# A change to a kernel

A Trainium2 kernel in Tile. Each change is traced through the code before it is run; then its result is given, and at the end why.

## The inputs

From the reference program:

~~~python
D_MODEL = 1024
BATCH = 1
SEQ = 2048
DEPTH = 2
N_MIXERS = 2
N_GLA = (DEPTH + 1) // N_MIXERS
N_RWKV = DEPTH // N_MIXERS
GLA_HEADS = 4
GLA_KEY_WIDTH = D_MODEL // 2
GLA_VAL_WIDTH = D_MODEL
GLA_DK = GLA_KEY_WIDTH // GLA_HEADS
GLA_DV = GLA_VAL_WIDTH // GLA_HEADS
GLA_GATE_RANK = 16
GLA_GATE_NORMALIZER = 16.0
GLA_CHUNK = 64
GLA_IN = 2 * GLA_KEY_WIDTH + 2 * GLA_VAL_WIDTH + GLA_GATE_RANK
RWKV_HEAD = 64
RWKV_WIDTH = D_MODEL
RWKV_HEADS = RWKV_WIDTH // RWKV_HEAD
RWKV_DECAY_RANK = 64
RWKV_ICLR_RANK = 64
RWKV_IN = 4 * RWKV_WIDTH + RWKV_DECAY_RANK + RWKV_ICLR_RANK
RMS_EPS = 1e-6
GN_EPS = 64e-5
kernel_name = "hybrid_gla_rwkv7_interleaved"
_first_inputs = setup_inputs
_narrow_inputs = setup_inputs
~~~

The reference program's inputs, by name, type and shape:

~~~text
x: float32 [1, 2048, 1024]
gla_pre_norm: float32 [1, 1024]
gla_w_in: float32 [1, 1024, 3088]
gla_w_alpha_up: float32 [1, 16, 512]
gla_b_alpha: float32 [1, 512]
gla_head_norm: float32 [1, 256]
gla_w_out: float32 [1, 1024, 1024]
gla_post_norm: float32 [1, 1024]
rwkv_pre_norm: float32 [1, 1024]
rwkv_w_in: float32 [1, 1024, 4224]
rwkv_mu: float32 [1, 4224]
rwkv_w0: float32 [1, 1024]
rwkv_w_decay_up: float32 [1, 64, 1024]
rwkv_a0: float32 [1, 1024]
rwkv_w_iclr_up: float32 [1, 64, 1024]
rwkv_k_k: float32 [1, 1024]
rwkv_k_a: float32 [1, 1024]
rwkv_r_k: float32 [1, 16, 64]
rwkv_ln_w: float32 [1, 1024]
rwkv_ln_b: float32 [1, 1024]
rwkv_w_out: float32 [1, 1024, 1024]
rwkv_post_norm: float32 [1, 1024]
~~~

## The kernel

This version passes the check below. Parts that the changes do not touch are left out, as marked.

~~~python
import math
from contextlib import ExitStack
import concourse.bass as bass
import concourse.tile as tile
from concourse import mybir
from concourse._compat import with_exitstack
F32 = mybir.dt.float32
F32R = mybir.dt.float32r
AF = mybir.ActivationFunctionType
ALU = mybir.AluOpType
PSUM = bass.MemoryType.PSUM
DRAM = bass.MemoryType.DRAM
P = 128
T = 2048
D = 1024
NK = D // P
HALF = 1024
NH = T // HALF
TB = 512
NTB = HALF // TB
C = 64
NC_ = TB // C
GH, GDK, GDV = 4, 128, 256
SC = 128
NS = TB // SC
NHP = 8
RMS_EPS = 1e-6
GN_EPS = 64e-5
KAPPA = math.exp(-0.5)
_INS = ["x", "gla_pre_norm", "gla_w_in", "gla_w_alpha_up", "gla_b_alpha", "gla_head_norm", "gla_w_out",
        "gla_post_norm", "rwkv_pre_norm", "rwkv_w_in", "rwkv_mu", "rwkv_w0", "rwkv_w_decay_up", "rwkv_a0",
        "rwkv_w_iclr_up", "rwkv_k_k", "rwkv_k_a", "rwkv_r_k", "rwkv_ln_w", "rwkv_ln_b", "rwkv_w_out",
        "rwkv_post_norm"]
_OUTS = [((1, T, D), "float32")]
class Trunk:
    def __init__(self, ctx, tc, ins, out):
        self.tc, self.nc, self.i, self.out = tc, tc.nc, ins, out
        self.sb = ctx.enter_context(tc.tile_pool(name="sb", bufs=1))
        self.pp = ctx.enter_context(tc.tile_pool(name="pp", bufs=1, space=PSUM))
        self.dr = ctx.enter_context(tc.tile_pool(name="dr", bufs=1, space=DRAM))
        self.n = 0
        self.last = {}
    BUFS = dict(R=4, ws=1, wh=2, wl=2, A=5, ra=3, ve=5, BK=5, bk=1, kx=2, rx=2, vx=2, sg=3, bv=3, ts=1, s=1, ce=1,
                a=1, kkx=1, sq=1, y=1, AD=1, L=1, Tl=1, TD=1, TT=1, pp=1, wt=1, T=1, wa=1, xw=1, xa=1, us=1,
                st=4, cs=4, s1=8)
    PB = dict(pj=2, tp=2, x=1, ch=2, y=1)
    def t(self, tag, *shape, dt=F32):
        self.n += 1
        return self.sb.tile([P, *shape], dt, tag=tag, name=f"{tag}_{self.n}", bufs=self.BUFS[tag])
    def const(self, name, shape, dt=F32):
        return self.sb.tile(shape, dt, tag=name, name=name, bufs=1)
    def ps(self, tag, shape):
        self.n += 1
        return self.pp.tile(shape, F32, tag=tag, name=f"ps_{tag}_{self.n}", bufs=self.PB[tag])
    def mm(self, out, lhsT, rhs, start=True, stop=True):
        return self.nc.tensor.matmul(out, lhsT, rhs, start=start, stop=stop)
    def order(self, key, ins):
        prev = self.last.get(key)
        if prev is not None:
            self.tc.add_manual_dep(ins.ins, prev.ins.name,
                                   mybir.DependencyInfo(mybir.DependencyClass.NoSync, mybir.DependencyReason.DATA),
                                   reason="accumulation groups of one bank")
        self.last[key] = ins
    def mm3(self, out, lh, ll, rh, rl, nk, lsel, rsel, key=None, first=True, last=True):
        n = 3 * nk
        j = 0
        for k in range(nk):
            for a, b in ((lh, rh), (lh, rl), (ll, rh)):
                ins = self.mm(out, lsel(a, k), rsel(b, k), start=first and j == 0, stop=last and j == n - 1)
                if key is not None:
                    self.order(key, ins)
                j += 1
    def blocksum(self, out, hi, lo):
        self.mm(out, self.bo, hi, stop=False)
        self.mm(out, self.bo, lo, start=False)
    def split(self, src, hi, lo, quick=False):
        g = self.nc.gpsimd
        if not quick:
            g.tensor_scalar(hi, src, 1.0, 0.0, op0=ALU.mult, op1=ALU.add)
            g.tensor_sub(lo, src, hi.bitcast(F32))
            return
        n = src.shape[-1] // 2
        for c in (slice(0, n), slice(n, 2 * n)):
            self.nc.scalar.copy(hi[:, c], src[:, c])
            self.nc.vector.tensor_sub(lo[:, c], src[:, c], hi[:, c].bitcast(F32))
    def wblock(self, src, a, b, quick=False):
        nc = self.nc
        w = a * b
        hi = self.t("wh", 1024, dt=F32R)
        lo = self.t("wl", 1024, dt=F32R)
        st = self.t("ws", 1024)[:, :w]
        nc.sync.dma_start(st.rearrange("p (k c) -> p k c", k=a), src.rearrange("(k p) c -> p k c", p=P))
        self.split(st, hi[:, :w], lo[:, :w], quick)
        return (hi[:, :w].rearrange("p (k c) -> p k c", k=a), lo[:, :w].rearrange("p (k c) -> p k c", k=a))
    def thrice(self, src, a, b):
# ... lines 96 to 99 left out
        raw = st[:, 896:].rearrange("p (k c) -> p k c", k=a)
# ... lines 101 to 103 left out
        for c in (0, 32, 64):
            nc.gpsimd.tensor_scalar(st[:, 0:w].rearrange("p (k c) -> p k c", k=a)[:, :, c:c + b], raw, 1.0, 0.0,
                                    op0=ALU.mult, op1=ALU.add)
        self.split(st[:, 0:w], hi[:, :w], lo[:, :w])
        return (hi[:, :w].rearrange("p (k c) -> p k c", k=a), lo[:, :w].rearrange("p (k c) -> p k c", k=a))
    def quarters(self, src, done):
        hi = self.t("R", NK, TB, dt=F32R)
        lo = self.t("R", NK, TB, dt=F32R)
        done.append((hi, lo))
        def one(m):
            st = self.t("ws", 2, TB)
            self.nc.sync.dma_start(st, src[2 * m * P:2 * (m + 1) * P, :].rearrange("(k p) c -> p k c", p=P))
            k = slice(2 * m, 2 * m + 2)
            self.nc.scalar.copy(hi[:, k, :], st)
            self.nc.vector.tensor_sub(lo[:, k, :], st, hi[:, k, :].bitcast(F32))
        return [lambda m=m: one(m) for m in range(4)]
    def setup(self):
        nc, i = self.nc, self.i
        g = nc.gpsimd
        nc.scalar.preload_act_table_set("natural_log_exp_and_others")
        ident = self.ident = self.const("ident", [P, P])
        g.memset(ident, 0.0)
        g.affine_select(out=ident, in_=ident, compare_op=ALU.not_equal, fill=1.0, base=0, pattern=[[-1, P]],
                        channel_multiplier=1)
        mk = self.mask = self.const("mask", [P, P])
        g.memset(mk, 1.0)
        for h in (0, 64):
            g.affine_select(out=mk[h:h + 64, 0:64], in_=mk[h:h + 64, 0:64], compare_op=ALU.is_gt, fill=0.0, base=0,
                            pattern=[[1, 64]], channel_multiplier=-1)
            g.affine_select(out=mk[h:h + 64, 64:128], in_=mk[h:h + 64, 64:128], compare_op=ALU.is_ge, fill=0.0,
                            base=0, pattern=[[1, 64]], channel_multiplier=-1)
        gm = self.gmask = self.t("AD", P)
        g.memset(gm, 1.0)
        g.affine_select(out=gm, in_=gm, compare_op=ALU.is_ge, fill=0.0, base=0, pattern=[[1, P]],
                        channel_multiplier=-1)
        bo = self.t("y", P)
        g.memset(bo, 0.0)
        g.memset(bo[0:64, 0:64], 1.0)
        g.memset(bo[64:128, 64:128], 1.0)
        self.bo = self.const("bo", [P, P], F32R)
        nc.vector.tensor_copy(self.bo, bo)
        cen = self.cen = self.const("cen", [P, P])
        g.memset(cen, 0.0)
        for h in (0, 64):
            g.tensor_scalar(cen[h:h + 64, h:h + 64], ident[h:h + 64, h:h + 64], 1.0, -1.0 / 64, op0=ALU.mult,
                            op1=ALU.add)
        m01 = self.m01 = self.const("m01", [P, 2])
        g.memset(m01, 0.0)
        for q in range(4):
            g.memset(m01[32 * q:32 * q + 32, q % 2:q % 2 + 1], 1.0)
        m4q = self.const("m4q", [P, 4, 4])
        m4 = self.m4 = self.const("m4", [P, 4])
        id32 = self.id32 = self.const("id32", [P, 32])
        X = mybir.AxisListType.X
        nc.vector.tensor_reduce(m4q, ident.rearrange("p (q r c) -> p q r c", q=4, r=4), axis=X, op=ALU.add)
        nc.vector.tensor_reduce(m4, m4q.rearrange("p q r -> p r q"), axis=X, op=ALU.add)
        nc.vector.tensor_reduce(id32, ident.rearrange("p (q j) -> p j q", q=4), axis=X, op=ALU.add)
        cc = self.cc = self.const("cc", [P, 6])
        for j, v in enumerate((1.0, 15 * math.log(2.0), GN_EPS, -0.5)):
            g.memset(cc[:, j:j + 1], v)
        self.one, self.c15, self.geps, self.nhalf = (cc[:, j:j + 1] for j in range(4))
        m5 = self.m520 = self.const("m520", [P, 520], mybir.dt.bfloat16)
        g.memset(m5, 1.0)
        g.memset(m5[:, 0:520:65], 0.0)
        rows = self.t("L", 1024)
# ... lines 169 to 174 left out
        for name, ap, nb in vecs:
            src = ap.rearrange("o h d -> o (h d)") if len(ap.shape) == 3 else ap
            nc.sync.dma_start(rows[r:r + nb, 0:P], src.rearrange("o (j p) -> (o j) p", p=P))
            pos[name] = (r, nb)
            r += nb
        tp = self.ps("tp", [P, 512])
        nc.tensor.transpose(tp[:, 0:tot], rows[0:tot, 0:P], ident[0:tot, 0:tot])
        prm = self.const("prm", [P, tot])
        nc.vector.tensor_copy(prm, tp[:, 0:tot])
        self.v = {n: prm[:, a:a + b] for n, (a, b) in pos.items()}
        neg = self.const("neg", [P, 33 + 24])
        self.v["omu"], self.v["nw0"], self.v["na0"], self.v["oka"] = (neg[:, 0:33], neg[:, 33:41], neg[:, 41:49],
                                                                       neg[:, 49:57])
        for dst, src, bias in (("omu", "mu", 1.0), ("nw0", "w0", 0.0), ("na0", "a0", 0.0), ("oka", "ka", 1.0)):
            nc.vector.tensor_scalar(self.v[dst], self.v[src], -1.0, bias, op0=ALU.mult, op1=ALU.add)
        self.uh = self.const("uh", [P, 2, P], F32R)
        self.Q = [self.t(t, GDV) for t in ("Tl", "TD", "TT", "wt")]
        for q in self.Q:
            g.memset(q, 0.0)
        self.S = self.const("S", [P, NHP, C])
        g.memset(self.S, 0.0)
        self.carr = self.const("carr", [P, 33])
        g.memset(self.carr, 0.0)
        self.x1 = [self.dr.tile([HALF, D], F32, tag=f"x1_{h}", name=f"x1_{h}", bufs=1) for h in range(NH)]
        self.h2 = [self.dr.tile([D, HALF], F32, tag=f"h2_{h}", name=f"h2_{h}", bufs=1) for h in range(NH)]
        self.raw = self.dr.tile([HALF, TB], F32, tag="raw", name="raw", bufs=1)
        self.ys = [[self.dr.tile([D, HALF], F32, tag=f"ys_{l}_{h}", name=f"ys_{l}_{h}", bufs=1) for h in range(NH)]
                   for l in range(2)]
    def rstd(self, ss, n):
        nc = self.nc
        w = ss.shape[1]
        u = self.t("s1", 8)
        nc.vector.tensor_scalar(u[:, 0:w], ss, 1.0 / n, RMS_EPS, op0=ALU.mult, op1=ALU.add)
        r = self.t("s1", 8)
        nc.gpsimd.tensor_tensor(r[:, 0:w], u[:, 0:w], self.nhalf.broadcast_to([P, w]), op=ALU.pow)
        return r[:, 0:w]
    def prenorm(self, src, gb, done):
        nc = self.nc
        hi = self.t("R", NK, TB, dt=F32R)
        lo = self.t("R", NK, TB, dt=F32R)
        done.append((hi, lo))
        n = 0
        for j in range(4):
            cols = slice(j * P, (j + 1) * P)
            xt = self.t(("bk", "L")[j % 2], D)
            nc.sync.dma_start(xt, src[cols, :])
            ss = self.t("s1", 8)
            nc.scalar.activation(lo[:, :, cols], xt.rearrange("p (k c) -> p k c", k=NK), AF.Square,
                                 accum_out=ss[:, 0:1])
            r = self.rstd(ss[:, 0:1], D)
            for kg in range(2):
                c2 = slice(kg * TB, (kg + 1) * TB)
                nc.vector.scalar_tensor_tensor(xt[:, c2], xt[:, c2], r, gb[kg], op0=ALU.mult, op1=ALU.mult)
            for kg in range(2):
                yield 0.2 + 0.1 * n
                tp = self.ps("tp", [P, 4, P])
                n += 1
                for k in range(4):
                    nc.tensor.transpose(tp[:, k, :], xt[:, (kg * 4 + k) * P:(kg * 4 + k + 1) * P], self.ident)
                o = hi[:, kg * 4:kg * 4 + 4, cols]
                nc.scalar.copy(o, tp)
                nc.vector.tensor_sub(lo[:, kg * 4:kg * 4 + 4, cols], tp, o.bitcast(F32))
    def acc(self, py, lh, ll, W):
        for k in range(NK):
            if k % 2 == 0:
                yield
            for m, (a, b) in enumerate(((lh, W[0]), (lh, W[1]), (ll, W[0]))):
                self.mm(py, a[:, k, :], b[:, k, :], start=k == 0 and m == 0, stop=k == NK - 1 and m == 2)
    def outfirst(self, take, W):
        for j in range(8):
            lh, ll = take()
            py = self.ps("pj", [P, TB])
            yield from self.acc(py, lh, ll, W)
            o = self.t(("kx", "rx")[j % 2], TB)
            self.nc.scalar.copy(o, py)
            self.nc.sync.dma_start(self.raw[j * P:(j + 1) * P, :], o)
    def outproj(self, take, W, g, res, dst, raw=None, g2=None, h2=None):
        nc = self.nc
        c2 = lambda ch: slice(ch * TB, (ch + 1) * TB)
        t = self.t("bk", D)
        nc.sync.dma_start(t, g[0].partition_broadcast(P))
        gb = [t[:, c2(ch)] for ch in range(2)]
        gb2 = [self.t("vx", TB) for _ in range(2)] if h2 is not None else ()
        for ch, t in enumerate(gb2):
            nc.sync.dma_start(t, g2[0, c2(ch)].partition_broadcast(P))
        def finish(half, j, py, ss):
            rows = slice(j * P, (j + 1) * P)
            xt = [self.t(("kx", "rx")[ch], TB) for ch in range(2)]
            for ch in range(2):
                nc.sync.dma_start(xt[ch], res[half][rows, c2(ch)])
            nc.vector.tensor_add(ss[:, 2:3], ss[:, 0:1], ss[:, 1:2])
            r = self.rstd(ss[:, 2:3], D)
            o = [self.t(("s", "ce")[ch], TB) for ch in range(2)]
            for ch in range(2):
                nc.vector.scalar_tensor_tensor(o[ch], py[ch], r, gb[ch], op0=ALU.mult, op1=ALU.mult)
                nc.gpsimd.tensor_tensor(xt[ch], xt[ch], o[ch], op=ALU.add)
                nc.sync.dma_start(dst[half][rows, c2(ch)], xt[ch])
            if h2 is None:
                return
            hs = [self.t(("sq", "a")[ch], TB) for ch in range(2)]
            for ch in range(2):
                nc.scalar.activation(hs[ch], xt[ch], AF.Square, accum_out=ss[:, 4 + ch:5 + ch])
            nc.vector.tensor_add(ss[:, 6:7], ss[:, 4:5], ss[:, 5:6])
            r = self.rstd(ss[:, 6:7], D)
            for ch in range(2):
                nc.vector.scalar_tensor_tensor(hs[ch], xt[ch], r, gb2[ch], op0=ALU.mult, op1=ALU.mult)
                tp = self.ps("ch", [P, 4, P])
                for k in range(4):
                    nc.tensor.transpose(tp[:, k, :], hs[ch][:, k * P:(k + 1) * P], self.ident)
                o = self.t("sg", 4, P)
                nc.scalar.copy(o, tp)
                nc.sync.dma_start(h2[half][c2(ch), rows].rearrange("(k p) t -> p k t", p=P), o)
        groups = [[(half, j)] for half in range(NH) for j in range(8)]
        groups[-2:] = [groups[-2] + groups[-1]]
        for grp in groups:
            py = {}
            ss = {j: self.t("s1", 8) for j in grp}
            lhs = {j: take() for j in grp}
            for ch in range(2):
                for j in grp:
                    if raw is not None and j[0] == 0 and ch == 0:
                        p = self.t("vx", TB)
                        nc.sync.dma_start(p, raw[j[1] * P:(j[1] + 1) * P, :])
                    else:
                        p = self.ps(("pj", "tp")[ch], [P, TB])
                        yield from self.acc(p, *lhs[j], W[ch])
                    nc.scalar.activation(self.t("kkx", TB), p, AF.Square, accum_out=ss[j][:, ch:ch + 1])
                    py[j, ch] = p
            for j in grp:
                finish(*j, (py[j, 0], py[j, 1]), ss[j])
            if h2 is not None and grp[0] == (0, 3):
                self.prefetch()
    def layer1out(self, x):
        i = self.i
        W, loaded = [], []
        blocks = [self.ys[0][half][:, j * P:(j + 1) * P] for half in range(NH) for j in range(8)]
# ... lines 311 to 319 left out
        def load():
            if blocks:
                loaded.append(self.wblock(blocks.pop(0), NK, P))
        def take():
            load()
            return loaded.pop(0)
# ... lines 326 to 328 left out
    def prefetch(self):
        self.first = [self.t("A", 2, TB) for _ in range(4)]
        for m, t in enumerate(self.first):
            self.nc.sync.dma_start(t, self.h2[0][2 * m * P:2 * (m + 1) * P, 0:TB].rearrange("(k p) c -> p k c", p=P))
    def sigmoid(self, o, src, bias=None):
        a = self.nc.scalar.activation
        if bias is None:
            a(o, src, AF.Exp, scale=-1.0)
        else:
            a(o, src, AF.Exp, scale=-1.0, bias=bias)
        a(o, o, AF.Ln, bias=self.one)
        a(o, o, AF.Exp, scale=-1.0)
    def gla(self):
# ... lines 342 to 352 left out
        blocks, loaded = [], []
        for half, h, tbs in units:
# ... lines 355 to 359 left out
        def load():
            if blocks:
                b = blocks.pop(0)
                loaded.append(self.wblock(*b, quick=True) if b[2] > 16 else self.thrice(*b))
        def take():
            load()
            return loaded.pop(0)
        self.us = self.t("us", 2, P)
# ... lines 368 to 372 left out
        for u, (half, h, tbs) in enumerate(units):
# ... lines 374 to 384 left out
    def load_alpha(self, h):
        for r in (0, 32, 64):
            self.nc.sync.dma_start(self.us[r:r + 16, 0, :], self.i["gla_w_alpha_up"][0, :, h * P:(h + 1) * P])
        up = self.uh[0:96, 0, :]
        self.nc.gpsimd.tensor_scalar(up, self.us[0:96, 0, :], 1.0, 0.0, op0=ALU.mult, op1=ALU.add)
        self.nc.gpsimd.tensor_sub(up[64:96], self.us[64:96, 0, :], up[64:96].bitcast(F32))
    def gla_proj(self, u, half, h, nxt, tbs, hT, take, ads, res):
        nc, i = self.nc, self.i
        n, tot = 0, NK * (6 + (h == 0)) * len(tbs)
        late = []
        def feat(pp, W, tb):
            nonlocal n
            for k in range(NK):
                yield n / tot
                n += 1
                for m, (a, b) in enumerate(((W[0], hT[tb][0]), (W[0], hT[tb][1]), (W[1], hT[tb][0]))):
                    self.mm(pp, a[:, k, :], b[:, k, :], start=k == 0 and m == 0, stop=k == NK - 1 and m == 2)
                if k == 2:
                    while late:
                        late.pop(0)()
        if h == 0:
            W = take()
            for tb in tbs:
                pa = self.ps("pj", [P, TB])
# ... lines 409 to 463 left out
        for which in range(2, 6):
            W = take()
            for tb, o in zip(tbs, res):
                pp = self.ps("pj", [P, NS, SC])
# ... lines 468 to 483 left out
    def gla_rec(self, half, h, tb, span, q, k, v, sg, f):
        nc = self.nc
        at = lambda p: span[0] + span[1] * p
        Q = self.Q[h]
# ... lines 488 to 528 left out
        for b in range(2):
# ... lines 530 to 537 left out
            nc.sync.dma_start(self.ys[0][half][r0:r0 + P, tb * TB:(tb + 1) * TB], oT)
    def shifted(self, pp, blk, o):
        nc = self.nc
        ts = self.t("ts", 520)
        cr = self.carr[:, blk:blk + 1]
        nc.scalar.activation(ts[:, 1:TB + 1], pp, AF.Copy, scale=self.v["mu"][:, blk:blk + 1])
        nc.gpsimd.tensor_scalar(ts[:, 0:1], cr, 1.0, 0.0, op0=ALU.mult, op1=ALU.add)
        nc.gpsimd.tensor_scalar(cr, ts[:, TB:TB + 1], 1.0, 0.0, op0=ALU.mult, op1=ALU.add)
        nc.vector.scalar_tensor_tensor(o, pp, self.v["omu"][:, blk:blk + 1], ts[:, 0:TB], op0=ALU.mult, op1=ALU.add)
    def projw(self, hT, W, blk, o):
        wh, wl = W
        pp = self.ps("pj", [P, TB])
        n = 0
        for k in range(NK):
            for a, b in ((wh, hT[0]), (wh, hT[1]), (wl, hT[0])):
                if n % 6 == 0:
                    yield
                self.mm(pp, a[:, k, :], b[:, k, :], start=n == 0, stop=n == 3 * NK - 1)
                n += 1
        self.shifted(pp, blk, o)
    def tanh(self, o):
        nc = self.nc
        z = o[0:64, :]
        nc.scalar.activation(z, z, AF.Exp, scale=-2.0)
        nc.vector.tensor_scalar(z, z, 1.0, None, op0=ALU.add)
        for c in range(0, TB, P):
            nc.vector.reciprocal(z[:, c:c + P], z[:, c:c + P])
        nc.vector.tensor_scalar(z, z, 2.0, -1.0, op0=ALU.mult, op1=ALU.add)
    def lowrank(self, o):
        nc = self.nc
        xw, xa = self.t("xw", TB, dt=F32R), self.t("xa", TB, dt=F32R)
        H = (slice(0, 64), slice(64, 128))
        for h, x in zip(H, (xw, xa)):
            nc.scalar.copy(x[h], o[h])
            nc.vector.tensor_sub(o[h], o[h], x[h].bitcast(F32))
        def swap():
            ps = self.ps("pj", [P, TB])
            for h in range(2):
                self.mm(ps[H[1 - h]], self.ident[H[h], H[h]], o[H[h]])
            nc.scalar.copy(xw[H[1]], ps[H[1]])
            nc.vector.tensor_copy(xa[H[0]], ps[H[0]])
        return (xw, xa), swap
    def load_up(self, hp):
        nc, i = self.nc, self.i
        us = self.t("us", 2, P)
        for b, w in enumerate((i["rwkv_w_decay_up"], i["rwkv_w_iclr_up"])):
            for h in (0, 64):
                nc.sync.dma_start(us[h:h + 64, b, :], w[0, :, hp * P:(hp + 1) * P])
        nc.gpsimd.tensor_scalar(self.uh, us, 1.0, 0.0, op0=ALU.mult, op1=ALU.add)
        for b in range(2):
            q = slice(64 * b, 64 * b + 64)
            nc.gpsimd.tensor_sub(self.ul[q, b, :], us[q, b, :], self.uh[q, b, :].bitcast(F32))
    AHEAD = 0
    MORE = (0, 0, 0, 0, 0, 0, 0, 4)
    EVERY = 2
    LATER = (600, 200, 300)
    END = (16, 12, 20, 20)
    def rwkv(self, g, out):
        nc, i = self.nc, self.i
        w, wo = i["rwkv_w_in"][0], i["rwkv_w_out"][0]
        off = dict(kx=8, rx=0, vx=16, sg=24, wa=32)
        steps = [(half, hp, tb) for half in range(NH) for tb in range(NTB) for hp in range(NHP)]
        N = len(steps)
        hT, W, tiles, built, loaded, quarters = [], [], {}, {}, [], []
        keys = []
        for n in range(-1, N):
            m = n + 1
            if m < N:
                keys += [("wa", m)] * (m == 0) + [("wa", m + self.AHEAD)] * (n > 0 and (m + self.AHEAD) % NHP == 0 and m + self.AHEAD < N)
                keys += [("kx", m), ("rx", m)]
            keys += [("sg", n)] * (n >= 0)
            keys += [("vx", m)] * (m < N)
        blocks = []
        for name, m in keys:
            blk = off[name] + (steps[m][1] if name != "wa" else 0)
            blocks.append((w[:, blk * P:(blk + 1) * P], NK, P, m == 0))
        yrows = lambda half, j, quick: (self.ys[1][half][:, j * P:(j + 1) * P], NK, P, quick)
        blocks += [yrows(0, j, False) for j in range(8)]
        blocks += [yrows(half, j, True) for half in range(NH) for j in range(8)]
        def load():
            if blocks:
                with self.tc.high_priority(offset=-self.LATER[2]):
                    loaded.append(self.wblock(*blocks.pop(0)))
            if quarters and (len(blocks) % self.EVERY == 0 or len(blocks) < 25):
                with self.tc.high_priority(offset=-self.LATER[0]):
                    quarters.pop(0)()
        def take():
            load()
            return loaded.pop(0)
        act_t = lambda q: self.h2[q // NTB][:, (q % NTB) * TB:(q % NTB + 1) * TB]
        def stream():
            load()
            for name, m in keys:
                half, hp, tb = steps[m]
                blk = off[name] + (hp if name != "wa" else 0)
                o = tiles[name, m] = self.t(name, TB)
                yield from self.projw(hT[m // NHP], take(), blk, o)
                if name == "wa":
                    self.tanh(o)
                if name == "kx" and m % NHP == 0:
                    tiles["wa", m], swap = self.lowrank(tiles["wa", m])
                if name == "rx" and m % NHP == 0:
                    swap()
                if name == "sg" and (m == 0 or hp == NHP - 1):
                    q = m // NHP + 2 if m else 1
                    if q < NH * NTB:
                        quarters.extend(self.quarters(act_t(q), hT))
                    else:
                        ch = q - NH * NTB
                        quarters.extend(self.quarters(wo[:, ch * TB:(ch + 1) * TB], W))
            yield from self.outfirst(take, W[0])
            yield from self.outproj(take, W, g, self.x1, out, raw=self.raw)
        hi, lo = self.t("R", NK, TB, dt=F32R), self.t("R", NK, TB, dt=F32R)
        hT.append((hi, lo))
        for m, t in enumerate(self.first):
            k = slice(2 * m, 2 * m + 2)
            nc.scalar.copy(hi[:, k, :], t)
            (nc.gpsimd if m == 3 else nc.vector).tensor_sub(lo[:, k, :], t, hi[:, k, :].bitcast(F32))
        self.ul = self.const("ul", [P, 2, P], F32R)
        for b in range(2):
            q = slice(64 - 64 * b, 128 - 64 * b)
            nc.gpsimd.tensor_scalar(self.ul[q, b, :], self.ident[q, :], 0.0, 0.0, op0=ALU.mult, op1=ALU.add)
        filler = stream()
        def fill(cnt):
            for c in range(cnt):
                yield c / cnt
                next(filler, None)
        def build(n):
            half, hp, tb = steps[n]
            k, r, v = (tiles.pop((t, n)) for t in ("kx", "rx", "vx"))
            nx = steps[n + 1][1] if n + 1 < N else None
            built[n] = yield from self.rbuild(hp, tb, tiles["wa", n - hp], nx, k, r, v)
        def solve(n):
            ra, A, BK, ve, bv, pc, AD = built[n]
            yield from self.rsolve(ra, A, BK, AD)
        def rec(n):
            half, hp, tb = steps[n]
            ra, A, BK, ve, bv, pc, AD = built[n]
            built[n] = yield from self.rrec(hp, ra, A, BK, ve, pc)
            built[n] += (bv,)
        def post(n):
            half, hp, tb = steps[n]
            yield from self.rpost(half, hp, tb, tiles.pop(("sg", n)), *built.pop(n))
        self.load_up(0)
        for _ in range(4 * 4 + 1):
            next(filler)
        for n in range(N + 3):
            cnt = 16 + self.MORE[n % NHP] * (n < N - NHP) if n + 1 < N else self.END[n + 1 - N]
            with self.tc.manual_schedule(engines={mybir.EngineType.PE}):
                self.merge(*(f(n - d) for d, f in ((3, post), (2, rec), (1, solve), (0, build)) if 0 <= n - d < N),
                           fill(cnt))
        for _ in filler:
            pass
    SLOTS = 16
    POS = (0.07, 0.25, 0.5, 0.63)
    def merge(self, *gens):
        act = [[next(g, None), j, g] for j, g in enumerate(gens)]
        while True:
            act = [a for a in act if a[0] is not None]
            if not act:
                return
            a = min(act, key=lambda a: (int(a[0] * self.SLOTS + 1e-6), a[1]))
            a[0] = next(a[2], None)
    def rbuild(self, hp, tb, wa, nx, kx, rx, vx):
        nc = self.nc
        act, dve, pool = nc.scalar, nc.vector, nc.gpsimd
        col = lambda n: self.v[n][:, hp:hp + 1]
        V3 = lambda a: a.rearrange("p (c t) -> p c t", c=NC_)
        f1 = lambda a: a.rearrange("p c t -> p (c t)")
        yield 0.0
        pw = self.ps("tp", [P, TB])
        for u in (self.uh, self.ul):
            self.mm(pw, u[:, 0, :], wa[0], start=u is self.uh, stop=u is self.ul)
        s = self.t("s", NC_, C + 1)
        pool.memset(s[:, :, 0:1], 0.0)
        self.sigmoid(s[:, :, 1:C + 1], V3(pw), col("nw0"))
        ce = self.t("ce", NC_, C + 1)
        dve.tensor_tensor_scan(f1(ce), self.m520, f1(s), 0.0, op0=ALU.mult, op1=ALU.add)
        em = V3(f1(s)[:, 0:TB])
        act.activation(em, ce[:, :, 1:C + 1], AF.Exp, scale=KAPPA)
        ep = ce
        act.activation(f1(ep), f1(ce), AF.Exp, scale=-KAPPA)
        pc = self.t("cs", 8)
        pool.tensor_scalar(pc, ep[:, :, C], 1.0, 0.0, op0=ALU.mult, op1=ALU.add)
        yield self.POS[0]
        pa = self.ps("tp", [P, TB])
        for u in (self.uh, self.ul):
            self.mm(pa, u[:, 1, :], wa[1], start=u is self.uh, stop=u is self.ul)
        if nx is not None:
            self.load_up(nx)
        a = self.t("a", TB)
        self.sigmoid(a, pa, col("na0"))
        kkx = self.t("kkx", TB)
        pool.tensor_scalar(kkx, kx, col("kk"), 0.0, op0=ALU.mult, op1=ALU.add)
        sq = self.t("sq", TB)
        hl = self.t("bk", 2, TB, dt=F32R)
# ... lines 734 to 739 left out
        act.activation(sq, pn, AF.Ln, scale=2.0 ** 30)
        act.activation(sq, sq, AF.Exp, scale=-0.5, bias=self.c15)
        dve.scalar_tensor_tensor(kkx, sq, 1e12, kkx, op0=ALU.min, op1=ALU.mult)
        ra = self.t("ra", NC_, 2 * C)
# ... lines 744 to 746 left out
        bk = self.t("bk", NC_, 3 * C)
# ... lines 748 to 750 left out
        pool.tensor_tensor(kx, kx, a, op=ALU.mult)
# ... lines 752 to 758 left out
        H = (slice(0, 64), slice(64, 128))
# ... lines 760 to 764 left out
        ve = []
        for cg in range(2):
# ... lines 767 to 771 left out
        A = [self.t("A", 4, 2, 2 * C) for _ in range(2)]
        lh = (bk[H[0], :, 0:2 * C], bk[H[1], :, C:3 * C])
        mk = self.mask.unsqueeze(1).broadcast_to([P, 4, 2 * C])
        for cg in range(2):
# ... lines 776 to 784 left out
        BK = [self.t("BK", 4, 2, C) for _ in range(2)]
# ... lines 786 to 791 left out
        for h in range(2):
            for cg in range(2):
                act.copy(BK[cg][:, :, h, :], pB[h][:, cg * 4:cg * 4 + 4, :])
        yield 0.97
        pb = self.ps("tp", [P, TB])
        self.blocksum(pb, rh, rl)
        bv = self.t("bv", TB)
        dve.tensor_mul(bv, pb, vx)
        AD = self.t("AD", 32, NC_)
        for h in range(2):
            for b in range(2):
                q = slice(64 * h + 32 * b, 64 * h + 32 * b + 32)
                for cg in range(2):
                    act.copy(AD[q, :, cg * 4:cg * 4 + 4].rearrange("p t c -> p c t"), A[cg][q, :, h, 32 * b:32 * b + 32])
        return ra, A, BK, ve, bv, pc, AD
    def rsolve(self, ra, A, BK, AD):
        nc = self.nc
        act, dve, pool = nc.scalar, nc.vector, nc.gpsimd
        H = (slice(0, 64), slice(64, 128))
        yield 0.0
        L = self.t("L", 32, 32)
        dve.transpose(L, AD.unsqueeze(2).broadcast_to([P, 32, 4, NC_]))
        Lr = L.rearrange("p t (m r) -> p t m r", r=4)
        Tl = self.t("Tl", 32, 8)
        dve.tensor_scalar(Tl, Lr[:, :, :, 0], self.m4[:, 0:1], None, op0=ALU.mult)
        for r in range(1, 4):
            dve.scalar_tensor_tensor(Tl, Lr[:, :, :, r], self.m4[:, r:r + 1], Tl, op0=ALU.mult, op1=ALU.add)
        for s in range(1, 31):
            n, w = 31 - s, (s + 3) // 4
            u = self.t("pp", 72)[:, 0:n * w].rearrange("p (t m) -> p t m", t=n)
            dve.tensor_mul(u, L[:, s + 1:32, s:s + 1].broadcast_to([P, n, w]),
                           Tl[:, s:s + 1, 0:w].broadcast_to([P, n, w]))
            dve.tensor_add(Tl[:, s + 1:32, 0:w], Tl[:, s + 1:32, 0:w], u)
        TD = self.t("TD", NC_, 32)
        dve.transpose(TD.rearrange("p c (m r) -> p m r c", r=4), Tl.rearrange("p t m -> p m t"))
        pool.tensor_tensor(TD, TD, self.id32.unsqueeze(1).broadcast_to([P, NC_, 32]), op=ALU.add)
        TT = self.t("TT", NC_, 32)
        dve.transpose(TT.rearrange("p c j -> p (c j)"), TD.rearrange("p c j -> p (c j)"))
        yield 0.70
        pW = self.ps("x", [P, NC_, 32])
        for c in range(NC_):
            for h in range(2):
                a0, a1 = slice(64 * h, 64 * h + 32), slice(64 * h + 32, 64 * h + 64)
                self.mm(pW[a1, c, :], A[c // 4][a0, c % 4, h, 32:64], TD[a0, c, :])
        Wt = self.t("wt", NC_, 32)
        for h in range(2):
            a1 = slice(64 * h + 32, 64 * h + 64)
            act.copy(Wt[a1], pW[a1])
        Ti = self.t("T", NC_, C)
        pool.tensor_scalar(Ti[:, :, 0:32], TD, self.m01[:, 0:1], 0.0, op0=ALU.mult, op1=ALU.add)
        pool.tensor_scalar(Ti[:, :, 32:64], TD, self.m01[:, 1:2], 0.0, op0=ALU.mult, op1=ALU.add)
        yield 0.76
        pT = self.ps("x", [P, NC_, 32])
        for c in range(NC_):
            for h in range(2):
                a1 = slice(64 * h + 32, 64 * h + 64)
                self.mm(pT[a1, c, :], TT[a1, c, :], Wt[a1, c, :])
        for h in range(2):
            a1 = slice(64 * h + 32, 64 * h + 64)
            act.copy(Ti[a1, :, 0:32], pT[a1])
        for h in range(2):
            for cg in range(2):
                pool.tensor_scalar(A[cg][H[h], :, h, 0:C], ra[H[h], cg * 4:cg * 4 + 4, 0:C], 1.0, 0.0, op0=ALU.mult,
                                   op1=ALU.add)
        for cg in range(2):
            yield 0.83 + 0.07 * cg
            pX = self.ps("x", [P, 4, 2, C])
            for cc in range(4):
                c = cg * 4 + cc
                for h in range(2):
                    self.mm(pX[H[h], cc, 0, :], Ti[H[h], c, :], BK[cg][H[h], cc, h, :])
                    self.mm(pX[H[h], cc, 1, :], Ti[H[h], c, :], A[cg][H[h], cc, h, C:])
            for h in range(2):
                act.copy(BK[cg][H[h], :, h, :], pX[H[h], :, 0, :])
                act.copy(A[cg][H[h], :, h, C:], pX[H[h], :, 1, :])
    def rrec(self, hp, ra, A, BK, ve, pc):
        nc = self.nc
        act, dve, pool = nc.scalar, nc.vector, nc.gpsimd
        H = (slice(0, 64), slice(64, 128))
        col = lambda n: self.v[n][:, hp:hp + 1]
        yield 0.0
        S = self.S[:, hp, :]
        act.copy(ve[0][H[0], 0, 0, :], S[H[0]])
        act.copy(ve[0][H[1], 0, 1, :], S[H[1]])
        py = self.ps("y", [P, NC_, C])
        key = py.tensor.name
        for c in range(NC_):
            p_c = pc[:, c:c + 1]
            cg, cc = c // 4, c % 4
            yield c / 8
            pe = self.ps("ch", [P, C])
            for h in range(2):
                self.mm(pe[H[h]], A[cg][:, cc, h, 0:C], ve[cg][:, cc, h, :])
            act.copy(ve[cg][H[0], cc, 0, :], pe[H[0]])
            act.copy(ve[cg][H[1], cc, 1, :], pe[H[1]])
            yield (c + 0.5) / 8
            pS = self.ps("ch", [P, C])
            for h in range(2):
                self.mm(pS[H[h]], BK[cg][:, cc, h, :], ve[cg][:, cc, h, :])
            sp = self.t("st", C)
            pool.tensor_scalar(sp, S, p_c, 0.0, op0=ALU.mult, op1=ALU.add)
            for h in range(2):
                self.order((key, h), self.mm(py[H[h], c, :], S[H[h]], ra[H[h], c, C:], stop=False))
                self.order((key, h), self.mm(py[H[h], c, :], ve[cg][:, cc, h, :], A[cg][:, cc, h, C:],
                                                  start=False))
            if c < NC_ - 1:
                for h in range(2):
                    dve.scalar_tensor_tensor(ve[(c + 1) // 4][H[h], (c + 1) % 4, h, :], pS[H[h]], p_c[H[h]], sp[H[h]], op0=ALU.mult,
                                             op1=ALU.add)
                Sn = self.t("st", C)
            else:
                Sn = self.S[:, hp, :]
            dve.scalar_tensor_tensor(Sn, pS, p_c, sp, op0=ALU.mult, op1=ALU.add)
            S = Sn
        y = self.t("y", TB)
        pyf = py.rearrange("p c t -> p (c t)")
        act.copy(y, pyf)
        return (y,)
    def rpost(self, half, hp, tb, g, y, bv):
        nc = self.nc
        act, dve, pool = nc.scalar, nc.vector, nc.gpsimd
        col = lambda n: self.v[n][:, hp:hp + 1]
        yield self.POS[2]
        y2 = self.t("T", TB)
        yh, yl = self.t("sq", TB, dt=F32R), self.t("a", TB, dt=F32R)
        act.activation(y2, y, AF.Square)
        act.activation(yh, y, AF.Square)
        dve.tensor_sub(yl, y2, yh.bitcast(F32))
        yield self.POS[3]
        pn = self.ps("ch", [P, TB])
        self.blocksum(pn, yh, yl)
        act.activation(y2, pn, AF.Ln, scale=1.0 / C, bias=self.geps)
        act.activation(y2, y2, AF.Exp, scale=-0.5)
        pool.tensor_tensor(y, y, y2, op=ALU.mult)
        dve.scalar_tensor_tensor(y, y, col("lw"), bv, op0=ALU.mult, op1=ALU.add)
        self.sigmoid(y2, g)
        pool.tensor_tensor(g, g, y2, op=ALU.mult)
        dve.scalar_tensor_tensor(y, y, col("lb"), g, op0=ALU.add, op1=ALU.mult)
        nc.sync.dma_start(self.ys[1][half][hp * P:(hp + 1) * P, tb * TB:(tb + 1) * TB], y)
@with_exitstack
def trunk_kernel(ctx: ExitStack, tc: tile.TileContext, ins: dict, out: bass.AP):
    k = Trunk(ctx, tc, ins, out)
    k.setup()
    rows = lambda a, h: a[0, h * HALF:(h + 1) * HALF, :]
    k.gla()
    both = lambda a: [rows(a, h) for h in range(NH)]
    k.layer1out(both(ins["x"]))
    k.rwkv(ins["rwkv_post_norm"], both(out))
def kernel(**inputs):
    import numpy as _np
    import concourse.bacc as _bacc
    from concourse.bass_utils import run_bass_kernel_spmd as _run
    nc = _bacc.Bacc("TRN2", target_bir_lowering=False, num_devices=1)
    arrays, args = {}, {}
    for name in _INS:
        a = _np.ascontiguousarray(inputs[name])
        arrays[f"in_{name}_dram"] = a
        args[name] = nc.dram_tensor(f"in_{name}_dram", a.shape, mybir.dt.from_np(a.dtype), kind="ExternalInput").ap()
    shape, dtype = _OUTS[0]
    out = nc.dram_tensor("out_0_dram", shape, mybir.dt.from_np(_np.dtype(dtype)), kind="ExternalOutput").ap()
    with tile.TileContext(nc, schedule_with_timeline_sim=True) as tc:
        trunk_kernel(tc, args, out)
    r = _run(nc, [arrays], core_ids=[0])
    return r.results[0]["out_0_dram"]
~~~

## The check

Each version is built for the chip and then run in the instruction-level simulator with its race detector on. The run must end, and the outputs must be finite and agree with the reference within bounds. A version can fail by a data race, a semaphore race, a deadlock, NaN or inf, wrong values, a read of memory that it has not written, or a refusal by the build. The simulator fills memory that was never written with NaN and refuses most reads of bytes that still belong to an earlier tile. Tile gives a tile its slot at its first write; tiles of one tag take their slots in the order in which the code first writes them, while other ready work may be reordered; a deadlock over slots is found when the kernel is built. The race detector takes semaphore waits and drains, with what follows from them, as order. Queue order serves between TensorE's matmuls and transposes, except in the row-tile case below; on another engine it does not order a compute instruction's write after an earlier compute instruction's read, whatever the distance. It also counts as data races, when nothing orders them, two engines on one PSUM bank and 32-partition quadrant, reads included; two matmuls from different row tiles of one tiling mode into one bank and quadrant; and two Pool instructions in which different Q7 cores both read or both write the same 16 partitions, the cores being counted from each operand's start partition. A wait on an engine's compute instruction covers its earlier compute instructions. Most reads of SBUF or PSUM bytes last written under another tensor's name are refused, padding included.

## Change 1, to the kernel above

~~~diff
--- before.py
+++ after.py
@@ -40,8 +40,8 @@
         self.dr = ctx.enter_context(tc.tile_pool(name="dr", bufs=1, space=DRAM))
         self.n = 0
         self.last = {}
-    BUFS = dict(R=4, ws=1, wh=2, wl=2, A=5, ra=3, ve=5, BK=5, bk=1, kx=2, rx=2, vx=2, sg=3, bv=3, ts=1, s=1, ce=1,
-                a=1, kkx=1, sq=1, y=1, AD=1, L=1, Tl=1, TD=1, TT=1, pp=1, wt=1, T=1, wa=1, xw=1, xa=1, us=1,
+    BUFS = dict(R=4, ws=1, wh=2, wl=2, A=5, ra=3, ve=5, BK=5, bk=1, kx=2, rx=2, vx=2, sg=2, bv=3, ts=1, s=1, ce=1,
+                a=1, kkx=1, sq=1, y=1, AD=1, L=1, Tl=1, TD=1, TT=1, pp=1, wt=1, wa=1, xw=1, xa=1, us=1,
                 st=4, cs=4, s1=8)
     PB = dict(pj=2, tp=2, x=1, ch=2, y=1)
     def t(self, tag, *shape, dt=F32):
@@ -147,10 +147,6 @@
         for h in (0, 64):
             g.tensor_scalar(cen[h:h + 64, h:h + 64], ident[h:h + 64, h:h + 64], 1.0, -1.0 / 64, op0=ALU.mult,
                             op1=ALU.add)
-        m01 = self.m01 = self.const("m01", [P, 2])
-        g.memset(m01, 0.0)
-        for q in range(4):
-            g.memset(m01[32 * q:32 * q + 32, q % 2:q % 2 + 1], 1.0)
         m4q = self.const("m4q", [P, 4, 4])
         m4 = self.m4 = self.const("m4", [P, 4])
         id32 = self.id32 = self.const("id32", [P, 32])
@@ -240,14 +236,12 @@
                 yield
             for m, (a, b) in enumerate(((lh, W[0]), (lh, W[1]), (ll, W[0]))):
                 self.mm(py, a[:, k, :], b[:, k, :], start=k == 0 and m == 0, stop=k == NK - 1 and m == 2)
-    def outfirst(self, take, W):
-        for j in range(8):
-            lh, ll = take()
-            py = self.ps("pj", [P, TB])
-            yield from self.acc(py, lh, ll, W)
-            o = self.t(("kx", "rx")[j % 2], TB)
-            self.nc.scalar.copy(o, py)
-            self.nc.sync.dma_start(self.raw[j * P:(j + 1) * P, :], o)
+    def outfirst(self, j, y, W):
+        py = self.ps("pj", [P, TB])
+        yield from self.acc(py, *y, W)
+        o = self.t(("kx", "rx")[j % 2], TB)
+        self.nc.scalar.copy(o, py)
+        self.nc.sync.dma_start(self.raw[j * P:(j + 1) * P, :], o)
     def outproj(self, take, W, g, res, dst, raw=None, g2=None, h2=None):
         nc = self.nc
         c2 = lambda ch: slice(ch * TB, (ch + 1) * TB)
@@ -587,7 +581,6 @@
         for b in range(2):
             q = slice(64 * b, 64 * b + 64)
             nc.gpsimd.tensor_sub(self.ul[q, b, :], us[q, b, :], self.uh[q, b, :].bitcast(F32))
-    AHEAD = 0
     MORE = (0, 0, 0, 0, 0, 0, 0, 4)
     EVERY = 2
     LATER = (600, 200, 300)
@@ -599,21 +592,22 @@
         steps = [(half, hp, tb) for half in range(NH) for tb in range(NTB) for hp in range(NHP)]
         N = len(steps)
         hT, W, tiles, built, loaded, quarters = [], [], {}, {}, [], []
-        keys = []
-        for n in range(-1, N):
+        keys, blocks = [], []
+        for n in range(-1, N + 1):
             m = n + 1
             if m < N:
-                keys += [("wa", m)] * (m == 0) + [("wa", m + self.AHEAD)] * (n > 0 and (m + self.AHEAD) % NHP == 0 and m + self.AHEAD < N)
-                keys += [("kx", m), ("rx", m)]
-            keys += [("sg", n)] * (n >= 0)
-            keys += [("vx", m)] * (m < N)
-        blocks = []
+                keys += [("wa", m)] * (m % NHP == 0) + [("kx", m), ("rx", m), ("vx", m)]
+            if n == N:
+                keys += [("out", j) for j in range(3)]
+            keys += [("sg", n - 1)] * (n > 0)
+        keys += [("out", j) for j in range(3, 8)]
         for name, m in keys:
+            if name == "out":
+                blocks.append((self.ys[1][0][:, m * P:(m + 1) * P], NK, P))
+                continue
             blk = off[name] + (steps[m][1] if name != "wa" else 0)
             blocks.append((w[:, blk * P:(blk + 1) * P], NK, P, m == 0))
-        yrows = lambda half, j, quick: (self.ys[1][half][:, j * P:(j + 1) * P], NK, P, quick)
-        blocks += [yrows(0, j, False) for j in range(8)]
-        blocks += [yrows(half, j, True) for half in range(NH) for j in range(8)]
+        blocks += [(self.ys[1][half][:, j * P:(j + 1) * P], NK, P, True) for half in range(NH) for j in range(8)]
         def load():
             if blocks:
                 with self.tc.high_priority(offset=-self.LATER[2]):
@@ -628,6 +622,9 @@
         def stream():
             load()
             for name, m in keys:
+                if name == "out":
+                    yield from self.outfirst(m, take(), W[0])
+                    continue
                 half, hp, tb = steps[m]
                 blk = off[name] + (hp if name != "wa" else 0)
                 o = tiles[name, m] = self.t(name, TB)
@@ -645,7 +642,6 @@
                     else:
                         ch = q - NH * NTB
                         quarters.extend(self.quarters(wo[:, ch * TB:(ch + 1) * TB], W))
-            yield from self.outfirst(take, W[0])
             yield from self.outproj(take, W, g, self.x1, out, raw=self.raw)
         hi, lo = self.t("R", NK, TB, dt=F32R), self.t("R", NK, TB, dt=F32R)
         hT.append((hi, lo))
@@ -657,6 +653,8 @@
         for b in range(2):
             q = slice(64 - 64 * b, 128 - 64 * b)
             nc.gpsimd.tensor_scalar(self.ul[q, b, :], self.ident[q, :], 0.0, 0.0, op0=ALU.mult, op1=ALU.add)
+        self.Ti = self.const("Ti", [P, NC_, 2 * C])
+        nc.gpsimd.memset(self.Ti, 0.0)
         filler = stream()
         def fill(cnt):
             for c in range(cnt):
@@ -682,7 +680,7 @@
         for _ in range(4 * 4 + 1):
             next(filler)
         for n in range(N + 3):
-            cnt = 16 + self.MORE[n % NHP] * (n < N - NHP) if n + 1 < N else self.END[n + 1 - N]
+            cnt = (16 if n else 12) + self.MORE[n % NHP] * (n < N - NHP) if n + 1 < N else self.END[n + 1 - N]
             with self.tc.manual_schedule(engines={mybir.EngineType.PE}):
                 self.merge(*(f(n - d) for d, f in ((3, post), (2, rec), (1, solve), (0, build)) if 0 <= n - d < N),
                            fill(cnt))
@@ -837,9 +835,13 @@
         for h in range(2):
             a1 = slice(64 * h + 32, 64 * h + 64)
             act.copy(Wt[a1], pW[a1])
-        Ti = self.t("T", NC_, C)
-        pool.tensor_scalar(Ti[:, :, 0:32], TD, self.m01[:, 0:1], 0.0, op0=ALU.mult, op1=ALU.add)
-        pool.tensor_scalar(Ti[:, :, 32:64], TD, self.m01[:, 1:2], 0.0, op0=ALU.mult, op1=ALU.add)
+        Ti = self.Ti
+        for q in range(4):
+            b = slice(32 * q, 32 * q + 32)
+            if q < 2:
+                act.copy(Ti[b, :, b], TD[b])
+            else:
+                pool.tensor_scalar(Ti[b, :, b], TD[b], 1.0, 0.0, op0=ALU.mult, op1=ALU.add)
         yield 0.76
         pT = self.ps("x", [P, NC_, 32])
         for c in range(NC_):
@@ -848,22 +850,25 @@
                 self.mm(pT[a1, c, :], TT[a1, c, :], Wt[a1, c, :])
         for h in range(2):
             a1 = slice(64 * h + 32, 64 * h + 64)
-            act.copy(Ti[a1, :, 0:32], pT[a1])
+            act.copy(Ti[a1, :, 64 * h:64 * h + 32], pT[a1])
         for h in range(2):
             for cg in range(2):
                 pool.tensor_scalar(A[cg][H[h], :, h, 0:C], ra[H[h], cg * 4:cg * 4 + 4, 0:C], 1.0, 0.0, op0=ALU.mult,
                                    op1=ALU.add)
+        X = self.t("L", NC_, 2 * C)
+        for cg in range(2):
+            for h in range(2):
+                c4 = slice(4 * cg, 4 * cg + 4)
+                act.copy(X[H[h], c4, 0:C], BK[cg][H[h], :, h, :])
+                act.copy(X[H[h], c4, C:], A[cg][H[h], :, h, C:])
         for cg in range(2):
             yield 0.83 + 0.07 * cg
-            pX = self.ps("x", [P, 4, 2, C])
+            pX = self.ps("x", [P, 4, 2 * C])
             for cc in range(4):
-                c = cg * 4 + cc
-                for h in range(2):
-                    self.mm(pX[H[h], cc, 0, :], Ti[H[h], c, :], BK[cg][H[h], cc, h, :])
-                    self.mm(pX[H[h], cc, 1, :], Ti[H[h], c, :], A[cg][H[h], cc, h, C:])
+                self.mm(pX[:, cc, :], Ti[:, 4 * cg + cc, :], X[:, 4 * cg + cc, :])
             for h in range(2):
-                act.copy(BK[cg][H[h], :, h, :], pX[H[h], :, 0, :])
-                act.copy(A[cg][H[h], :, h, C:], pX[H[h], :, 1, :])
+                act.copy(BK[cg][H[h], :, h, :], pX[H[h], :, 0:C])
+                act.copy(A[cg][H[h], :, h, C:], pX[H[h], :, C:])
     def rrec(self, hp, ra, A, BK, ve, pc):
         nc = self.nc
         act, dve, pool = nc.scalar, nc.vector, nc.gpsimd
@@ -912,7 +917,7 @@
         act, dve, pool = nc.scalar, nc.vector, nc.gpsimd
         col = lambda n: self.v[n][:, hp:hp + 1]
         yield self.POS[2]
-        y2 = self.t("T", TB)
+        y2 = self.t("ce", TB)
         yh, yl = self.t("sq", TB, dt=F32R), self.t("a", TB, dt=F32R)
         act.activation(y2, y, AF.Square)
         act.activation(yh, y, AF.Square)
~~~

### Trace

**1. The diff by hunk.**
- BUFS: `sg` 3 to 2, tag `T` removed.
- setup: `m01` removed.
- `outfirst`: handles one block and takes `(j, y, W)`.
- `AHEAD` goes. `keys` now has order kx, rx, vx of m, then sg of m-2, with three `out` keys before sg 31 and five after.
- `self.Ti`: a constant [128, 8, 128], zeroed once.
- Fill count of n=0 becomes 12.
- rsolve: `Ti` becomes block diagonal, `X` is a new `L` tile, and pX is one K=128 matmul per chunk.
- rpost: `y2` moves from `T` to `ce`.

**2. Key order and fill counts.** N = 32. Each projw yields 4 times (24 matmuls, every 6); acc also yields 4 times. The initial 17 `next` calls cover wa0, kx0, rx0, vx0 and stop at kx1's first yield, before its matmuls.
- Merge 0 (12): kx1, rx1, vx1 complete.
- Merge 1 (16): kx2, rx2, vx2, sg0.
- Merge 7 (20): wa8, kx8, rx8, vx8, sg6.
- Merge 30 (16): kx31, rx31, vx31, sg29.
- Merge 31 (END 16): sg30, out0, out1, out2.
- Merge 32 (12): sg31, out3, out4.

build(n) pops kx, rx, vx of n, always finished in merge n-1. post(k) pops sg k in merge k+3, and it was made in merge k+1. No KeyError arises from these pops.

**3. Are two `sg` slots enough in steady state?** In merge n, sg(n-3) and sg(n-2) are alive and sg(n-1) needs a slot. Its `shifted` is issued at c=15, slot 15. post(n-3) has its blocksum at slot 10 (0.63 × 16) and its last reads of g follow there in the code. The release precedes the new first write, so this is in order.

**4. Merge 31, where sg30 comes first.** Its `shifted` is at c=3, while sg28 is released only by post(28), whose `pn` is at slot 10. The scalar_tensor_tensor into sg30 therefore waits, holding its `pj` slot and `ts`. out0 can take the other `pj` slot, and its evacuation goes to `kx`, independent of sg. Can out1 at slot 8, ahead of `pn` in PE order, get a slot? Slots come from the free pool, and out0's is free again after `scalar.copy(o, py)`. out2 begins at slot 12, after `pn`. No second `shifted` needs `ts` here. Hence `pn` is reached, post(28) finishes and sg30 is written. The passing version had the same figure: sg31 at c=3 of merge 31, three slots filled by 28, 29, 30, and the same out0 to out2.

**5. Merge 32.** sg31 ends at c=3 of 12 and needs sg29's slot, released by post(29). Its `pj` is held until then. out3 runs in c=4 to 7 on the other one. out4's first matmul is c=8, position 0.667, slot 10, where post has index j=0 and goes first. No cycle.

**6. Activation tiles `R`, four slots, two pairs.** Quarters are queued after sg0 (hT[1]), sg7 (hT[2]), sg15 (hT[3]), sg23 (W[0]) and sg31 (W[1]). sg7 now comes after vx9; hT[2] is first read at wa16. Between them lie 6 × 4 = 24 loads, and a quarter goes on every second load, so 8 suffice. hT[1] has 20 loads before wa8. W[0] has 24 before out0. W[1] has fewer than 25 blocks left, so one quarter per load; out3 to out6 give four before outproj reads `W[1]`. Each new pair reuses the slots of a pair whose last reader, that same sg projection, is already traced.

**7. `out` blocks.** They read `self.ys[1][0]`, columns of half 0. Its last writer is post(15) in merge 18; out0 is loaded near the end of the run. The tuple has three entries and `quick` defaults to False, as passed explicitly before. `acc(py, *y, W)` receives hi, lo and W[0]. Correct.

**8. The values of Ti.** Before, even q put TD in columns 0:32 and odd q in 32:64 of a 64-wide tile. Now q puts it in 32q:32q+32 of a 128-wide tile, which is 64h plus the old column. The correction goes to rows 64h+32 onward, columns 64h:64h+32: also old column plus 64h. All else is written by `memset(self.Ti, 0.0)` and never again. So the K=128 product gives rows H[h] exactly Ti_h^T times X's rows H[h], plus zeros times the other half. X is written on both partition halves, all 8 chunks and both 64-column halves before pX, so no NaN meets a zero.

**9. Shapes and space.** pX is 4 × 128 fp32 = 2 KiB, one bank. X is 1024 fp32, the size tag `L` already has. The evacuations are [64, 4, 64] on each side. Ti adds 4096 bytes; `T` returns 2048, one `sg` slot at least 2048, and m01 its own. Growth is not positive.

**10. Pool and cores.** The new Pool copies start at partitions 64 and 96, so core 0 reads bytes of TD that core 4 or 6 wrote in the preceding add. The Trainium skill's GPSIMD page demands a semaphore wait here. This is a tracked read after write through TD, and Tile generates the waits; `load_up` exercises that same case with `uh[q]`. The copies also overwrite bytes of the Ti memset, a tracked write after write that the TD dependence chain through build(0) orders as well. q=2 and q=3 touch disjoint partitions; ACT takes q=0 and 1.

**11. Reuse of Ti and L.** The next step's writes to Ti wait for the pX reads, earlier in PE order. L's last DVE read is in the s loop, so X gets the slot without waiting on later PE work; the next L waits for pX of the previous merge. The evacuations overwrite A and BK after pX, which depended on X's copies of them. The Pool copy into A writes 0:C, disjoint from the C: that X reads.

**12. `y2` in `ce`.** It is traced at slot 8, after build's `ce`. Part of rbuild is left out, so the last reader of `ep` is not printed. The lines around `ra` stand beside those using `a`, and rpost already takes single-slot tag `a` at the same place. 512 values fit in 520, and only written ones are read. The next `ce` waits for post's Pool multiply, whose PE input is earlier.

**13. Unseen users.** gla, gla_proj and gla_rec are partly left out; whether they need three `sg` slots, tag `T` or `m01` cannot be read. outproj's `sg` tiles drain by DMA and work with two.

**14. Weighing.** The riskiest new access is sg30's write with only two slots, closed by the free `pj` slot that `scalar.copy(o, py)` gives back and by post(28)'s reads. The residual risk lies in the unseen GLA uses of `sg` and the last reader of `ep`. The printed lines show no fault, so the forecast is a pass.

Verdict before the run: it passes the check (chance of passing: 77 in 100).

### Result

The version passed the check.

## Why change 1 passed

A near version deadlocked:

~~~text
DeadlockException: Deadlock detected!
Tile sg_5447_27619 (needed by I-27827, InstTensorScalarPtr from kernel.py::542) is waiting for a slot of tag 'sg' of pool 'sb' (bufs=2); all of that tag's slots are held by sg_5290_26825, sg_5422_27453.
Tile ts_5524_27918 (needed by I-27920, InstTensorScalarPtr from kernel.py::540) is waiting for a slot of tag 'ts' of pool 'sb' (bufs=1); all of that tag's slots are held by ts_5504_27823.
Tile bk_5710_28890 (needed by I-28891, InstDMACopy from kernel.py::251) is waiting for a slot of tag 'bk' of pool 'sb' (bufs=1); all of that tag's slots are held by bk_5513_27850.
[cut]
~~~

From that version to this one:

~~~diff
--- before.py
+++ after.py
@@ -237,12 +237,10 @@
             for m, (a, b) in enumerate(((lh, W[0]), (lh, W[1]), (ll, W[0]))):
                 self.mm(py, a[:, k, :], b[:, k, :], start=k == 0 and m == 0, stop=k == NK - 1 and m == 2)
-    def outfirst(self, take, W):
-        for j in range(8):
-            lh, ll = take()
-            py = self.ps("pj", [P, TB])
-            yield from self.acc(py, lh, ll, W)
-            o = self.t(("kx", "rx")[j % 2], TB)
-            self.nc.scalar.copy(o, py)
-            self.nc.sync.dma_start(self.raw[j * P:(j + 1) * P, :], o)
+    def outfirst(self, j, y, W):
+        py = self.ps("pj", [P, TB])
+        yield from self.acc(py, *y, W)
+        o = self.t(("kx", "rx")[j % 2], TB)
+        self.nc.scalar.copy(o, py)
+        self.nc.sync.dma_start(self.raw[j * P:(j + 1) * P, :], o)
     def outproj(self, take, W, g, res, dst, raw=None, g2=None, h2=None):
         nc = self.nc
@@ -595,17 +593,20 @@
         N = len(steps)
         hT, W, tiles, built, loaded, quarters = [], [], {}, {}, [], []
-        keys = []
+        keys, blocks = [], []
         for n in range(-1, N + 1):
             m = n + 1
             if m < N:
                 keys += [("wa", m)] * (m % NHP == 0) + [("kx", m), ("rx", m), ("vx", m)]
+            if n == N:
+                keys += [("out", j) for j in range(3)]
             keys += [("sg", n - 1)] * (n > 0)
-        blocks = []
+        keys += [("out", j) for j in range(3, 8)]
         for name, m in keys:
+            if name == "out":
+                blocks.append((self.ys[1][0][:, m * P:(m + 1) * P], NK, P))
+                continue
             blk = off[name] + (steps[m][1] if name != "wa" else 0)
             blocks.append((w[:, blk * P:(blk + 1) * P], NK, P, m == 0))
-        yrows = lambda half, j, quick: (self.ys[1][half][:, j * P:(j + 1) * P], NK, P, quick)
-        blocks += [yrows(0, j, False) for j in range(8)]
-        blocks += [yrows(half, j, True) for half in range(NH) for j in range(8)]
+        blocks += [(self.ys[1][half][:, j * P:(j + 1) * P], NK, P, True) for half in range(NH) for j in range(8)]
         def load():
             if blocks:
@@ -622,4 +623,7 @@
             load()
             for name, m in keys:
+                if name == "out":
+                    yield from self.outfirst(m, take(), W[0])
+                    continue
                 half, hp, tb = steps[m]
                 blk = off[name] + (hp if name != "wa" else 0)
@@ -639,5 +643,4 @@
                         ch = q - NH * NTB
                         quarters.extend(self.quarters(wo[:, ch * TB:(ch + 1) * TB], W))
-            yield from self.outfirst(take, W[0])
             yield from self.outproj(take, W, g, self.x1, out, raw=self.raw)
         hi, lo = self.t("R", NK, TB, dt=F32R), self.t("R", NK, TB, dt=F32R)
~~~

The tightest place is merge 31. Tile follows the PE order traced there, and post(28) must issue `self.blocksum(pn, yh, yl)` at slot 10 before sg28's slot can free for sg30, whose `shifted` comes at c=3. Until then sg30 holds one of the two `pj` slots and the only `ts`. This version traces out0 next. `self.nc.scalar.copy(o, py)` needs neither `sg` nor `ts`, so the second `pj` slot comes back before out1's first matmul at c=8, slot 8. Then `pn` is reached. The line responsible is `if n == N: keys += [("out", j) for j in range(3)]`, placed before sg31.

The near version appended sg30 and sg31 together and ran `outfirst` after all keys. Its sg31 fell on c=4 to 7. The message fits. `sg_5447` waits while `sg_5290` and `sg_5422` hold the slots, by spacing likely sg30 behind sg28 and sg29. `ts_5524`, likely sg31's, waits for `ts_5504`. Both `pj` slots are then likely held (the printed part names no `pj`), so out0's matmul at slot 8 cannot issue and `pn`, behind it, never does. The `bk` wait is likely downstream.

The deciding rules are the check's slot rule and the order fixed by `manual_schedule`, both from the code and the check. Nothing of the near version reached a chip.

The trace in hindsight. The forecast was right. Step 4 decided it, naming the recycled `pj` slot and the absence of a second `shifted`; the near version's message bears out that reason.

Step 6 is false twice. "W[0] has 24 before out0": six groups of four keys plus sg30 give 25 takes. "Each new pair reuses the slots of a pair whose last reader, that same sg projection": not for hT[1], queued after sg0, since hT[0] is read up to sg7.

Step 12 rested on left-out lines of `rbuild` for the last reader of `ep`, and step 13 on left-out GLA lines. The pass settles both for this check: `ce`, two `sg` slots, and the loss of `T` and `m01` all hold. A chip run of this version: not run.

To carry over. When a tag loses a slot and projections are reordered, walk the last merges: between a projection waiting for its output slot and the PE instruction that leads to that slot's release, count the PSUM and scratch slots each intervening projection takes and whether it can give them back.
